# A change to a kernel

A Trainium2 kernel in Tile for eight cores. Each change is traced through the code before it is run; then its result is given, and at the end why.

## The inputs

From the reference program:

~~~python
D_MODEL = 2048
BATCH = 1
SEQ = 256
DEPTH = 2
GRID_W = 64
CTX_LEN = 256
HEAD_DIM = 128
GDN_HEADS = 8
NA_HEADS = 8
GDN_WIDTH = GDN_HEADS * HEAD_DIM
NA_WIDTH = NA_HEADS * HEAD_DIM
GDN_CONV = 5
GDN_CHUNK = 64
NA_KH = 8
NA_KW = 16
SC_CONV = 3
FFN_HIDDEN = -(-8 * D_MODEL // (3 * 256)) * 256
ROPE_THETA = 10000.0
NORM_EPS = 1e-6
EVEN_SEGS = (GDN_WIDTH, GDN_WIDTH, NA_WIDTH, NA_WIDTH, 2 * GDN_HEADS, 2 * GDN_HEADS, GDN_WIDTH, NA_WIDTH, GDN_WIDTH)
N_CTX_SEGS = 6
kernel_name = 'hybrid_gdn_natten_shortconv_dit'
_drawn_inputs = setup_float32
def setup_float32(seed: int = 0) -> dict:
    key = jax.random.key(0)
    ks = iter(jax.random.split(key, 32))
    n_even, n_odd = (DEPTH + 1) // 2, DEPTH // 2
    f32 = jnp.float32
    d = D_MODEL
    def normal(shape, scale):
        return jax.random.normal(next(ks), shape, f32) * scale
    def gain(shape):
        return 1.0 + normal(shape, 0.02)
    dt = jnp.exp(jax.random.uniform(next(ks), (n_even, 2, GDN_HEADS), f32,
                                    minval=math.log(1e-3), maxval=math.log(1e-1)))
    a_log = jnp.log(jax.random.uniform(next(ks), (n_even, 2, GDN_HEADS), f32, minval=1.0, maxval=16.0))
    mix_w = GDN_WIDTH + NA_WIDTH
    return {
        'x': normal((BATCH, SEQ, d), 1.0),
        'c': normal((BATCH, d), 1.0),
        'ctx': normal((BATCH, CTX_LEN, d), 1.0),
        'c_ctx': normal((d,), 1.0),
        'ada_w': normal((DEPTH, d, 6 * d), 0.5 * d ** -0.5),
        'ada_b': normal((DEPTH, 6 * d), 0.02),
        'norm_mix': gain((DEPTH, d)),
        'norm_ffn': gain((DEPTH, d)),
        'ffn_w_gate': normal((DEPTH, d, FFN_HIDDEN), d ** -0.5),
        'ffn_w_up': normal((DEPTH, d, FFN_HIDDEN), d ** -0.5),
        'ffn_w_down': normal((DEPTH, FFN_HIDDEN, d), FFN_HIDDEN ** -0.5),
        'final_norm': gain((d,)),
        'ev_w_in': normal((n_even, d, sum(EVEN_SEGS)), d ** -0.5),
        'ev_conv': normal((n_even, GDN_CONV, 3 * GDN_WIDTH), GDN_CONV ** -0.5),
        'ev_a_log': a_log,
        'ev_dt_bias': dt + jnp.log(-jnp.expm1(-dt)),
        'ev_gdn_norm': gain((n_even, HEAD_DIM)),
        'ev_rpb': normal((n_even, NA_HEADS, 2 * NA_KH - 1, 2 * NA_KW - 1), 0.1),
        'ev_w_out': normal((n_even, mix_w, d), mix_w ** -0.5),
        'od_w_in': normal((n_odd, d, 3 * d), d ** -0.5),
        'od_conv': normal((n_odd, SC_CONV, d), SC_CONV ** -0.5),
        'od_w_out': normal((n_odd, d, d), d ** -0.5),
    }
def setup_float32(seed=0):
    import zlib
    import numpy as np
    out = dict(_drawn_inputs(seed))
    spreads = {}
    factors = {'norm_mix': 4.565,
     'norm_ffn': 7.271,
     'final_norm': 2.784,
     'ev_gdn_norm': 8.0,
     'ev_rpb': 8.0}
    for name, (base, spread) in spreads.items():
        noise = np.random.default_rng([zlib.crc32(name.encode()), seed]).standard_normal(out[name].shape)
        drawn = base * np.exp(spread * noise) if base else spread * noise
        out[name] = jnp.asarray(drawn.astype(out[name].dtype))
    for name, factor in factors.items():
        out[name] = (out[name] * factor).astype(out[name].dtype)
    return out
def setup_inputs():
    return {k: jnp.asarray(v).astype(jnp.bfloat16) for k, v in setup_float32(0).items()}
~~~

## The kernel

This version passes the check below. Parts that the changes do not touch are left out, as marked.

~~~python
import math
import numpy as np
import concourse.bass as bass
from concourse import mybir
bf = mybir.dt.bfloat16
f32 = mybir.dt.float32
i32 = mybir.dt.int32
AF = mybir.ActivationFunctionType
ALU = mybir.AluOpType
AX = mybir.AxisListType
ALL = ("core_a", "core_b", "hbm")
G8 = [list(range(8))]
P = 128
D = 2048
EPS = 1e-6
XP = 132
LOADS_IN_FLIGHT = 2
def input_shard_spec():
    return {
        "norm_mix": (None, ALL),
        "norm_ffn": (None, ALL),
        "final_norm": (ALL,),
# ... lines 23 to 32 left out
def _bf16(a):
    import ml_dtypes
    return np.ascontiguousarray(a).astype(ml_dtypes.bfloat16)
def _constants():
# ... lines 37 to 50 left out
    for ch in range(64):
# ... lines 52 to 57 left out
    c["na_mask"] = _bf16(np.tile(np.where(win[::-1], 0.0, -1e30).astype(np.float32), (2, 4)))
    return c
class Chains:
    def __init__(self, t):
        self.t, self.cs, self.done = t, [], {}
    def add(self, prio, gen):
        self.cs.append(dict(p=prio, g=gen, r=0.0, need=[]))
    def run(self):
        while self.cs:
# ... lines 67 to 80 left out
            except StopIteration:
                self.cs.remove(c)
                continue
            if isinstance(v, list):
                c["need"] = v
            elif isinstance(v, float):
                c["r"] = max(c["r"], v)
            else:
                self.t += v[0]
                c["r"] = self.t + v[1]
                for n in v[2:]:
                    self.done[n] = c["r"]
def kernel(tc, ins, outs):
    nc = tc.nc
    ins = {k: v[:] for k, v in ins.items()}
    V, S, T, GP, SP = nc.vector, nc.scalar, nc.tensor, nc.gpsimd, nc.sync
    sync_dep = mybir.DependencyInfo(mybir.DependencyClass.Sync, mybir.DependencyReason.DATA)
    order_dep = mybir.DependencyInfo(mybir.DependencyClass.NoSync, mybir.DependencyReason.SCHED_ONLY)
    def behind(a, b):
        tc.add_manual_dep(a.ins, b.ins.name, order_dep, reason="order")
# ... lines 101 to 103 left out
    with ExitStack() as es:
# ... lines 105 to 107 left out
        pt = pg_stack.enter_context(tc.sbuf_pool(name="pt", bufs=2))
# ... lines 109 to 112 left out
        after = []
        def load(o, i):
            ins_ = SP.dma_start(out=o, in_=i)
            k = depth[0]
            if len(loads) >= k:
                tc.add_manual_dep(ins_.ins, loads[-k].ins.name, sync_dep, reason="pace")
            while after:
                tc.add_manual_dep(ins_.ins, after.pop().ins.name, sync_dep, reason="pace")
            loads.append(ins_)
            return ins_
        def mm_ps(name="mm"):
            return pp.tile([P, 512], f32, name=name, tag="mm", bufs=3)
        def g_ps(name="g", dt=f32):
            return pp.tile([P, 512 if dt == f32 else 1024], dt, name=name, tag="gg", bufs=3)
        def l_ps(name="l", dt=f32):
            return pp.tile([P, 512 if dt == f32 else 1024], dt, name=name, tag="lv", bufs=2)
        NB = dict(G=11, F=8, D=6)
        SHP = dict(G=[P, 2048], F=[P, 4 * 704], D=[P, D])
        hist = {k: [] for k in NB}
        pend = []
        class Ld:
            def __init__(self, tag, name, src, n=None, rows=P, width=None):
                self.tag, self.name, self.src, self.n, self.rows, self.width = tag, name, src, n, rows, width
                self.t, self.ret = None, False
                pend.append(self)
            def emit(self):
                t = pw.tile(SHP[self.tag], bf, name=self.name, tag=self.tag, bufs=NB[self.tag])
# ... lines 140 to 153 left out
            def __init__(self, f):
                self.emit = f
                pend.append(self)
        class Hold:
            def __init__(self):
                pend.append(self)
        def pump():
            while pend:
                ld = pend[0]
                if isinstance(ld, Hold):
                    return
                if ld.tag:
                    h = hist[ld.tag]
                    if len(h) >= NB[ld.tag] and not h[len(h) - NB[ld.tag]].ret:
                        return
                pend.pop(0).emit()
        def release(hold, ins_):
            after.append(ins_)
            pend.remove(hold)
            pump()
        def retire(lds):
            for ld in lds:
                ld.ret = True
            pump()
        alog = pd.tile([P, 2], bf, name="alog")
        dtb = pd.tile([P, 2], bf, name="dtb")
        xin, cin = ins["x"][0], ins["ctx"][0]
        xtok = {}
        def load_tok(T_):
            src = (xin, cin)[T_ // 2]
            xtok[T_] = Ld("G", f"tok{T_}", src[(T_ % 2) * P:(T_ % 2) * P + P, :])
# ... lines 185 to 188 left out
        def load_ada(l, s):
            return [Ld("G", f"ada{l}{s}{h}", aw[l].rearrange("(k p) n -> p k n", p=P)[:, h * 8:h * 8 + 8, bass.ds(pid * 256 + s * D, 256)], n=256) for h in range(2)]
        def wk(lds, kt):
            return lds[kt // 8].t[:, kt % 8, :]
        def load_cols256(name, src):
            return [Ld("G", f"{name}{h}", src[:, h * 8:h * 8 + 8], n=256) for h in range(2)]
        def load_gate_up(l):
            return {(nm, h): Ld("F", f"{nm}{l}{h}", ins["ffn_w_" + nm][l].rearrange("(k p) n -> p k n", p=P)[:, h * 4:h * 4 + 4, :], n=704)
                    for h in range(4) for nm in ("gate", "up")}
        def load_down(l):
            return [Ld("D", f"down{l}{j}", ins["ffn_w_down"][l, j * P:j * P + (P if j < 5 else 64), :], rows=P if j < 5 else 64) for j in range(6)]
        vrow = pd.tile([P, P], bf, name="vrow")
# ... lines 201 to 206 left out
        vrow2 = pd.tile([P, P], bf, name="vrow2")
        GP.memset(vrow2[:], 0.0)
        def small_loads():
            cv = ins["ev_conv"].flatten().rearrange("(a n) -> a n", n=1024)[:, bass.ds(pid * 128, 128)]
            SP.dma_start(out=vrow2[6:21, :], in_=cv)
            SP.dma_start(out=alog[:], in_=ins["ev_a_log"].flatten().unsqueeze(0).to_broadcast([P, 2]))
            SP.dma_start(out=dtb[:], in_=ins["ev_dt_bias"].flatten().unsqueeze(0).to_broadcast([P, 2]))
            SP.dma_start(out=vrow2[0:4, :], in_=ins["norm_ffn"].rearrange("l (q p) -> (l q) p", p=P))
            SP.dma_start(out=vrow2[4:6, :], in_=ins["final_norm"].rearrange("(q p) -> q p", p=P))
            SP.dma_start(out=vrow2[21:27, :], in_=ins["od_conv"][0].rearrange("t (q p) -> (t q) p", p=P))
        ones_f = pc.tile([P, P], f32, name="ones_f")
        GP.memset(ones_f[:], 1.0)
        zer_f = pd.tile([P, P], f32, name="zer_f")
        GP.memset(zer_f[:], 0.0)
        tri = pc.tile([P, 3 * P], f32, name="tri")
        triU, triL, identf = tri[:, 0:P], tri[:, P:2 * P], tri[:, 2 * P:3 * P]
        GP.affine_select(out=identf, in_=ones_f[:], pattern=[[1, P]], compare_op=ALU.is_equal, fill=0.0, base=0, channel_multiplier=-1)
        ident = pc.tile([P, P], bf, name="ident")
        V.tensor_copy(out=ident[:], in_=identf)
        mhalf = pc.tile([P, 4], f32, name="mhalf")
# ... lines 227 to 229 left out
        flip = pd.tile([P, P], bf, name="flip")
        GP.affine_select(out=flip[:, 0:64], in_=ones_f[:, 0:64], pattern=[[1, 64]], compare_op=ALU.is_equal, fill=0.0, base=-63, channel_multiplier=1)
        GP.affine_select(out=flip[:, 64:P], in_=ones_f[:, 64:P], pattern=[[1, 64]], compare_op=ALU.is_equal, fill=0.0, base=64 - 191, channel_multiplier=1)
        negm = pd.tile([P, 2, P], f32, name="negm")
        for d in range(2):
            GP.affine_select(out=negm[:, d, :], in_=zer_f[:], pattern=[[1 - 2 * d, P]], compare_op=ALU.is_ge, fill=-1e30, base=-1, channel_multiplier=2 * d - 1)
        ones_b = pc.tile([P, 2], bf, name="ones_b")
# ... lines 237 to 247 left out
        wab_t = pd.tile([P, 16, 32], bf, name="wab")
        Fn(lambda: small_loads())
        SEG = dict(ka=0, va=1024, kb=2048, vb=3072, qa=4128, qb=5152, za=6176)
        wseg = {}
        def load_seg(sg):
            wseg[sg] = Ld("G", "w_" + sg, wi[:, :, bass.ds(pid * P + SEG[sg], P)], n=P)
        lev = pd.tile([P, 7, 256], bf, name="lev")
        rope = pd.tile([P, 640], bf, name="rope")
        cosb, sinb, rotm = rope[:, 0:256], rope[:, 256:512], rope[:, 512:640]
        gn = pd.tile([P, P], bf, name="gn")
        namask = pd.tile([P, 256], bf, name="namask")
        biasm = pd.tile([P, 2, 256], bf, name="biasm")
        xown = pd.tile([P, 2, 256], bf, name="xown")
        def na_bias():
            rpb = ins["ev_rpb"]
            for r in range(4):
                b0 = rpb.offset + (7 - r) * 31 + 15 - 63
                src = bass.AP(rpb.tensor, b0, [[1, 64], [31, 4], [1, 64]])
                SP.dma_start(out=biasm[(r % 2) * 64:(r % 2) * 64 + 64, r // 2, :].rearrange("p (j k) -> p j k", k=64), in_=src)
            SP.dma_start(out=namask[:], in_=cst["na_mask"])
            SP.dma_start(out=gn[:], in_=ins["ev_gdn_norm"][0].unsqueeze(0).to_broadcast([P, P]))
            GP.tensor_tensor(out=biasm[:], in0=biasm[:], in1=namask[:].unsqueeze(1).to_broadcast([P, 2, 256]), op=ALU.add)
        def consts():
            SP.dma_start(out=rope[:], in_=cst["rope_b"])
            SP.dma_start(out=lev[:], in_=cst["lev"].rearrange("p (a b) -> p a b", b=256))
        load_seg("ka")
        pend.insert(ka_at, pend.pop())
        Fn(lambda: depth.__setitem__(0, LOADS_IN_FLIGHT))
# ... lines 276 to 281 left out
        for sg in ("qa", "vb", "za"):
# ... lines 283 to 301 left out
        def rsqrt_pool(v, n, name, add):
            y = pt.tile([P, n], f32, name="rp_y_" + name)
            a = pt.tile([P, n], f32, name="rp_a_" + name)
            V.tensor_scalar(out=a[:], in0=v, scalar1=add, scalar2=None, op0=ALU.add)
            GP.tensor_tensor(out=y[:], in0=a[:], in1=mhalf[:, 0:n], op=ALU.pow)
            return y
        def rsqrt(v, name, mul, add, n=1):
            y = pt.tile([P, n], f32, name="rs_y_" + name)
            a = pt.tile([P, n], f32, name="rs_a_" + name)
            w = pt.tile([P, n], f32, name="rs_w_" + name)
# ... lines 312 to 322 left out
            return y
        def hk(h, kt, c0, c1):
            return h[:, kt // 2, (kt % 2) * XP + c0:(kt % 2) * XP + c1]
        wz = pd.tile([P, 512], bf, name="wz")
        V.memset(wz[:], 0.0)
        def warm(n, lhsT, rhs):
            wps = g_ps("warm")
            for _ in range(n):
                T.matmul(wps[:, 0:rhs.shape[-1]], lhsT=lhsT, rhs=rhs, start=True, stop=True)
        warm(14, wz[:, 0:P], wz[:])
        ps = g_ps("vt_ps", bf)
        T.transpose(ps[:, 0:P], vrow[:], ident[:])
        vt = pc.tile([P, 60], f32, name="vt")
        V.tensor_copy(out=vt[:], in_=ps[:, 0:60])
        wz2 = pd.tile([P, 512], bf, name="wz2")
        V.tensor_scalar(out=wz2[:], in0=wz[:], scalar1=vt[:, 0:1], scalar2=None, op0=ALU.mult)
        warm(12, wz2[:, 0:P], wz2[:])
        csf = pd.tile([P, 2, 16], f32, name="csf")
        cs = pc.tile([P, 4, 16], bf, name="cs")
        S.activation(out=csf[:].rearrange("p a b -> p (a b)"), in_=vt[:, 0:32], func=AF.Silu)
        V.tensor_copy(out=cs[:, 0:2, :], in_=csf[:])
        V.tensor_tensor(out=cs[:, 2:4, :], in0=csf[:], in1=cs[:, 0:2, :], op=ALU.subtract)
        def adab_ap(l, s):
            b = 32 + (l * 6 + s) * 2
            return vt[:, b:b + 2]
        def ada_mm(w, ps_ap, rhs):
            for q in range(2):
                for kt in range(16):
                    mv = T.matmul(ps_ap[:, q, :], lhsT=wk(w, kt)[:, q * P:(q + 1) * P], rhs=rhs(kt), start=kt == 0, stop=kt == 15)
            return mv
        psa = mm_ps("ada0a")
        psc_ = psa[:, 0:8].rearrange("p (q v) -> p q v", v=4)
        psh_ = psa[:, 8:16].rearrange("p (q v) -> p q v", v=4)
        ada_mm(wsc1, psc_, lambda kt: cs[:, :, kt])
        ada_end = ada_mm(wsh1, psh_, lambda kt: cs[:, :, kt])
        e4 = pd.tile([P, 2, 4], f32, name="e4")
# ... lines 359 to 362 left out
        eall = pd.tile([P, 8, 8], f32, name="eall")
# ... lines 364 to 367 left out
        release(e1_hold, e4_last)
        retire(wsc1 + wsh1)
        shb = pd.tile([P, 8, 2, 2], bf, name="shb")
        def hx(kt, a=0, b=512):
            return h_t[kt // 4].t[:, kt % 4, a:b]
        junk = junk_t.t
        ssq = pd.tile([P, 4, 2], f32, name="ssq")
        last_evac = {}
        def stats(T_):
            src = xtok[T_].t
            i1 = S.activation(out=junk[:, 0:1152], in_=src[:, 0:1152], func=AF.Square, accum_out=ssq[:, T_, 0:1])
            i2 = V.scalar_tensor_tensor(out=junk[:, 1152:2048], in0=src[:, 1152:2048], scalar=1.0, in1=src[:, 1152:2048], op0=ALU.mult, op1=ALU.mult, accum_out=ssq[:, T_, 1:2])
            return i1, i2
        stats(2)
        behind(stats(3)[1], e4_last)
        r4 = pd.tile([P, 4], f32, name="r4")
        rball = pd.tile([P, 512], f32, name="rball")
        def row_r(v):
            ssv = pt.tile([P, 2], f32, name="ssv")
            c = slice(v * 2, v * 2 + 2)
            first = V.tensor_tensor(out=ssv[:], in0=ssq[:, c, 0], in1=ssq[:, c, 1], op=ALU.add)
            V.tensor_copy(out=r4[:, c], in_=rsqrt(ssv[:], "s", 1.0 / D, EPS, 2)[:])
            dgs = []
            for j in range(2):
                dgt = pt.tile([P, P], f32, name="dgr", bufs=4)
                V.tensor_scalar(out=dgt[:], in0=identf, scalar1=r4[:, v * 2 + j:v * 2 + j + 1], scalar2=None, op0=ALU.mult)
                dgs.append(dgt)
            def spread():
                rbp = g_ps("rbp")
                for j in range(2):
                    T.matmul(rbp[:, j * P:(j + 1) * P], lhsT=ones_f[:], rhs=dgs[j][:], start=True, stop=True)
                S.copy(out=rball[:, v * 256:v * 256 + 256], in_=rbp[:, 0:256])
            return first, spread
        for v, pair in ((1, (2, 3)), (0, (0, 1))):
            for b in range(4):
                if v == 0 and b == 2:
                    i1, i2 = stats(1)
                    behind(i1, last_evac["S"])
                    behind(i2, last_evac["V"])
                ps = (g_ps, l_ps)[b % 2]("hT", bf)
                for i, T_ in enumerate(pair):
                    for k4 in range(4):
                        hT_last = T.transpose(ps[:, k4 * 256 + i * P:k4 * 256 + (i + 1) * P], xtok[T_].t[:, (b * 4 + k4) * P:(b * 4 + k4 + 1) * P], ident[:])
                for k4 in range(4):
                    kt = b * 4 + k4
                    c0 = (kt % 2) * 4 + v
                    sc = eall[:, kt // 2, c0:c0 + 1]
                    o, i_ = hx(kt, v * 256, v * 256 + 256), ps[:, k4 * 256:(k4 + 1) * 256]
                    if b % 2 == 0:
                        last_evac["V"] = V.tensor_scalar(out=o, in0=i_, scalar1=sc, scalar2=None, op0=ALU.mult)
                    else:
                        last_evac["S"] = S.activation(out=o, in_=i_, func=AF.Copy, scale=sc)
            if v == 1:
                i1, i2 = stats(0)
                behind(i1, last_evac["S"])
                behind(i2, last_evac["V"])
                first, spread_c = row_r(1)
                behind(first, i2)
                V.tensor_copy(out=shb[:], in_=eall[:].rearrange("p r (q e) -> p r q e", e=4)[:, :, :, 2:4])
        spread_c()
        ps = g_ps("vt2_ps", bf)
        vt2_t = T.transpose(ps[:, 0:P], vrow2[:], ident[:])
        vt2 = pc.tile([P, 27], f32, name="vt2")
        V.tensor_copy(out=vt2[:], in_=ps[:, 0:27])
        dg = pd.tile([P, 15, P], bf, name="dg")
        for j in (0, 3, 6, 9, 12, 1, 4, 7, 10, 13, 2, 5, 8, 11, 14):
            behind(GP.tensor_scalar(out=dg[:, j, :], in0=ident[:], scalar1=vt2[:, 6 + j:7 + j], scalar2=None, op0=ALU.mult), ag_e)
        retire(list(xtok.values()) + [junk_t])
        ch = Chains(27.0)
        pads = {}
        for k, n in (("ka", 2), ("va", 2), ("qa", 1)):
            pads[k] = pd.tile([P, n, 260], bf, name="pad_" + k)
            GP.memset(pads[k][:, :, 0:2], 0.0)
            GP.memset(pads[k][:, :, 258:260], 0.0)
        qbT = pd.tile([P, 256], bf, name="qbT")
        kbT = pd.tile([P, 512], bf, name="kbT")
        vbT = pd.tile([P, 512], bf, name="vbT")
        zb = pd.tile([P, 256], bf, name="zb")
        def proj_chain():
            arr = dict(ka=27.0, va=30.0, kb=36.0, qb=39.0, qa=42.0, vb=45.0, za=48.0)
            for sg in ("ka", "va", "kb", "qb", "qa", "vb", "za"):
                yield arr[sg]
                n = 512 if sg in ("ka", "va", "kb", "vb") else 256
                ps = mm_ps("pj")
                for k in range(32 if sg == "ka" else 16):
                    kt = k % 16
                    c0, c1 = ((256, 512), (0, 256))[k // 16] if sg == "ka" else (0, n)
                    mv = T.matmul(ps[:, c0:c1], lhsT=wseg[sg].t[:, kt, :], rhs=hx(kt, c0, c1), start=kt == 0, stop=kt == 15)
                    if sg == "ka" and k == 9:
                        behind(mv, hT_last)
                    if sg == "ka" and k == 16:
                        behind(mv, vt2_t)
                    if kt % 2 == 1 and (k < 15 or 15 < k < 31):
                        yield ((c1 - c0) * 0.00103, 0.0)
                bps = ps[:, 256:258] if n == 256 else g_ps("bps")[:, 0:2]
                for kt in range(16):
                    T.matmul(bps, lhsT=wseg[sg].t[:, kt, :], rhs=shb[:, kt // 2, kt % 2, :], start=kt == 0, stop=kt == 15)
                bc_ = pt.tile([P, 2], f32, name="bcol")
                V.tensor_scalar(out=bc_[:], in0=bps, scalar1=128 ** -0.5 if sg == "qb" else 1.0, scalar2=None, op0=ALU.mult)
                tp = pt.tile([P, 512], f32, name="pjt", bufs=1)
                for v in reversed(range(n // 256)):
                    V.tensor_tensor(out=tp[:, v * 256:v * 256 + 256], in0=ps[:, v * 256:v * 256 + 256], in1=rball[:, v * 256:v * 256 + 256], op=ALU.mult)
                if sg == "za":
                    zth = pt.tile([P, 256], bf, name="zth", bufs=1)
                    V.tensor_scalar(out=tp[:, 0:256], in0=tp[:, 0:256], scalar1=bc_[:, 0:1], scalar2=None, op0=ALU.add)
                    S.activation(out=zth[:], in_=tp[:, 0:256], func=AF.Tanh, scale=0.5)
                    V.scalar_tensor_tensor(out=zb[:], in0=zth[:], scalar=1.0, in1=tp[:, 0:256], op0=ALU.add, op1=ALU.mult)
                else:
                    for v in reversed(range(n // 256)):
                        if sg in pads:
                            o = pads[sg][:, v, 2:258]
                            if sg == "ka":
                                V.tensor_scalar(out=o, in0=tp[:, v * 256:v * 256 + 256], scalar1=bc_[:, v:v + 1], scalar2=None, op0=ALU.add)
                                continue
                        else:
                            o = dict(kb=kbT, vb=vbT, qb=qbT)[sg][:, v * 256:v * 256 + 256]
                        S.activation(out=o, in_=tp[:, v * 256:v * 256 + 256], func=AF.Identity, bias=bc_[:, v:v + 1], scale=128 ** -0.5 if sg == "qb" else 1.0)
                retire([wseg[sg]])
                ch.done["p_" + sg] = ch.t + 1.5
                yield (n * 0.00103, 0.0)
            retire(h_t)
        gt = {}
        pidv = V.partition_id()
        beta = pd.tile([P, 4, 2], f32, name="beta")
        nbeta = pd.tile([P, 4, 2], f32, name="nbeta")
        g8 = pd.tile([P, 4, 2], f32, name="g8")
        gc = pd.tile([P, 16], f32, name="gc")
        egc = pd.tile([P, 8], f32, name="egc")
        ekd = pd.tile([P, 8], f32, name="ekd")
        egl = pd.tile([P, 8], f32, name="egl")
        Es = {gi: pd.tile([P, 4, P], bf, name=f"Es{gi}") for gi in range(2)}
        Ei = pd.tile([P, 4, P], bf, name="Ei")
        eq = pd.tile([P, 4, P], bf, name="eq")
        idb4 = ident[:].unsqueeze(1).to_broadcast([P, 4, P])
        def gate_chain():
            yield 28.0
            pab = l_ps("pab")[:, 0:192].rearrange("p (g n) -> p g n", n=32)
            for g in range(4):
                for kt in range(16):
                    T.matmul(pab[:, g, :], lhsT=hx(kt, g * P, g * P + P), rhs=wab_t[:, kt, :], start=kt == 0, stop=kt == 15)
            for v in range(2):
                for kt in range(16):
                    T.matmul(pab[:, 4 + v, :], lhsT=shb[:, kt // 2, kt % 2, v:v + 1].to_broadcast([P, P]), rhs=wab_t[:, kt, :], start=kt == 0, stop=kt == 15)
            row_r(0)[1]()
            ab6 = pd.tile([P, 6, 4], f32, name="ab6")
            abv = pd.tile([P, 4, 4], f32, name="abv")
            V.tensor_copy(out=ab6[:].unsqueeze(3), in_=pab.rearrange("p g (a h) -> p g a h", h=8)[:, :, :, bass.ds(pidv, 1)])
            V.tensor_tensor(out=abv[:], in0=ab6[:, 0:4, :], in1=r4[:].unsqueeze(2).to_broadcast([P, 4, 4]), op=ALU.mult)
            V.tensor_tensor(out=abv[:].rearrange("p (v g) n -> p v g n", g=2), in0=abv[:].rearrange("p (v g) n -> p v g n", g=2),
                            in1=ab6[:, 4:6, :].unsqueeze(2).to_broadcast([P, 2, 2, 4]), op=ALU.add)
            nea = pd.tile([P, 2], f32, name="nea")
            V.tensor_tensor(out=g8[:], in0=abv[:, :, 0:2], in1=dtb[:].unsqueeze(1).to_broadcast([P, 4, 2]), op=ALU.add)
            S.activation(out=g8[:], in_=g8[:], func=AF.Softplus)
            S.activation(out=nea[:], in_=alog[:], func=AF.Exp)
            S.activation(out=beta[:], in_=abv[:, :, 2:4], func=AF.Tanh, scale=0.5)
            V.tensor_scalar(out=nea[:], in0=nea[:], scalar1=-1.0, scalar2=None, op0=ALU.mult)
            V.tensor_tensor(out=g8[:], in0=g8[:], in1=nea[:].unsqueeze(1).to_broadcast([P, 4, 2]), op=ALU.mult)
            V.tensor_scalar(out=beta[:], in0=beta[:], scalar1=0.5, scalar2=0.5, op0=ALU.mult, op1=ALU.add)
            V.tensor_scalar(out=nbeta[:], in0=beta[:], scalar1=-1.0, scalar2=None, op0=ALU.mult)
            yield (2.4, 3.2)
            pgc = g_ps("pgc")
            gcp = pgc[:, 0:8].rearrange("p (t d) -> p t d", d=2)
            for d in range(2):
                T.matmul(gcp[:, :, d], lhsT=(triU, triL)[d], rhs=g8[:, :, d], start=True, stop=True)
            T.matmul(pgc[:, 8:16], lhsT=ones_f[:], rhs=g8[:].rearrange("p t d -> p (t d)"), start=True, stop=True)
            V.tensor_copy(out=gc[:], in_=pgc[:, 0:16])
            gdif = pd.tile([P, 8], f32, name="gdif")
            V.tensor_tensor(out=gdif[:], in0=gc[:, 8:16], in1=gc[:, 0:8], op=ALU.subtract)
            S.activation(out=egc[:], in_=gc[:, 0:8], func=AF.Exp)
            S.activation(out=ekd[:], in_=gdif[:], func=AF.Exp)
            S.activation(out=egl[:], in_=gc[:, 8:16], func=AF.Exp)
            yield (0.5, 0.2)
            for gi in (1, 0):
                pg = g_ps("pg")
                for j in range(4):
                    n = gi * 4 + j
                    T.matmul(pg[:, j * P:(j + 1) * P], lhsT=g8[:].rearrange("p t d -> p (t d)")[:, n:n + 1].to_broadcast([P, P]),
                             rhs=(triU, triL)[n % 2], start=True, stop=True)
                df = pt.tile([P, 512], f32, name="df", bufs=2)
                for j in range(4):
                    n = gi * 4 + j
                    V.scalar_tensor_tensor(out=df[:, j * P:(j + 1) * P], in0=pg[:, j * P:(j + 1) * P], scalar=gc[:, n:n + 1],
                                           in1=negm[:, n % 2, :], op0=ALU.subtract, op1=ALU.min)
                S.activation(out=Es[gi][:].rearrange("p a b -> p (a b)"), in_=df[:], func=AF.Exp)
                if gi == 0:
                    S.activation(out=eq[:].rearrange("p a b -> p (a b)"), in_=pg[:], func=AF.Exp)
                    GP.tensor_tensor(out=Ei[:], in0=Es[0][:], in1=idb4, op=ALU.add)
                yield (1.0, 1.8, f"E{gi}")
        def gather(pairs, a2a=()):
            both = list(pairs) + list(a2a)
            with tc.collective(replica_groups=G8, shared_outs=[o for o, _ in both], sems=len(both)) as cc:
                inc = []
                for k, (o, i) in enumerate(both):
                    if k < len(pairs):
                        inc.append(cc.remote_dma_broadcast_einops(o, i, remote_sem=cc.sems[k], repeat="R p f -> S p R f"))
                    else:
                        inc.append(cc.remote_dma_broadcast_einops(o, i, remote_sem=cc.sems[k], rearrange="R p S f -> S p R f"))
                for k, (o, _) in enumerate(both):
                    cc.wait_inc(cc.sems[k], inc[k], acquire=[o])
        def conv_mm(sg):
            si = ("ka", "va", "qa").index(sg)
            n = 512 if sg != "qa" else 256
            py = g_ps("py")
            for tap in range(5):
                T.matmul(py[:, 0:n], lhsT=dg[:, tap * 3 + si, :], rhs=pads[sg][:, :, tap:tap + 256], start=tap == 0, stop=tap == 4)
            return py
        def conv_step(sg):
            n = 512 if sg != "qa" else 256
            py = conv_mm(sg)
            th = pt.tile([P, 512], f32, name="th", bufs=1)
            S.activation(out=th[:, 0:n], in_=py[:, 0:n], func=AF.Tanh, scale=0.5)
            o = pd.tile([P, n], bf, name="s2_" + sg)
            V.scalar_tensor_tensor(out=o[:], in0=th[:, 0:n], scalar=1.0, in1=py[:, 0:n], op0=ALU.add, op1=ALU.mult)
            return o
        def normed(sg, name, post, res):
# ... lines 583 to 586 left out
            sq = pt.tile([P, 512], bf, name="sq", bufs=1)
            S.activation(out=sq[:, 0:n], in_=s2[:], func=AF.Square)
            yield (n * 0.0026, 2.0)
            pn = g_ps("pn")
            for t in range(nt):
                T.matmul(pn[:, 256 + t:257 + t], lhsT=sq[:, t * P:(t + 1) * P], rhs=ones_b[:, 0:1], start=True, stop=True)
            T.matmul(pn[:, 0:256], lhsT=rotm, rhs=s2[:, 0:256], start=True, stop=True)
            vn = pt.tile([P, nt], f32, name=f"vn{nt}")
# ... lines 595 to 597 left out
            for j in range(nt):
                dgt = pt.tile([P, P], f32, name="dgr", bufs=4)
                V.tensor_scalar(out=dgt[:], in0=identf, scalar1=rk[:, j:j + 1], scalar2=post, op0=ALU.mult, op1=ALU.mult)
                dgs.append(dgt)
            a1 = pt.tile([P, 256], bf, name="rp1", bufs=1)
            a2 = pt.tile([P, 256], bf, name="rp2", bufs=1)
# ... lines 604 to 606 left out
            yield (0.25, 2.8, "n2_" + sg)
            pb = g_ps("bc")
            for j in range(nt):
                T.matmul(pb[:, j * P:(j + 1) * P], lhsT=ones_f[:], rhs=dgs[j][:], start=True, stop=True)
            o = pd.tile([P, n], bf, name=name)
# ... lines 612 to 618 left out
        def nts(gi, lv):
            o = pd.tile([P, 4, P], bf, name="nts", tag=f"nts{gi}", bufs=2)
            (V if lv < 2 else GP).tensor_tensor(out=o[:].rearrange("p (t d) n -> p t (d n)", d=2), in0=NT[gi][:].rearrange("p (t d) n -> p t (d n)", d=2),
                             in1=lev[:, lv, :].unsqueeze(1).to_broadcast([P, 2, 256]), op=ALU.mult)
            return o
        def xtile(gi, nm):
            return pd.tile([P, 4, P], bf, name=nm, tag=f"{nm}{gi}", bufs=2)
        kr = pd.tile([P, 512], bf, name="kr")
        kkp = {}
        rho = pd.tile([P, 4], f32, name="rho")
        rinv = pd.tile([P, 4], f32, name="rinv")
        vk = pd.tile([P, 4], f32, name="vk")
        nbr2 = pd.tile([P, 4, 2], f32, name="nbr2")
        br = pd.tile([P, 4, 2], f32, name="br")
        nbr = pd.tile([P, 4, 2], f32, name="nbr")
        ekr = pd.tile([P, 8], f32, name="ekr")
        def kk_of(gi):
            ps = g_ps(f"kk{gi}")
            for t in range(2):
                c = slice(gi * 256 + t * P, gi * 256 + (t + 1) * P)
                T.matmul(ps[:, t * P:(t + 1) * P], lhsT=kr[:, c], rhs=kr[:, c], start=True, stop=True)
            kkp[gi] = ps
            pk = ps.bitcast(bf) if hasattr(ps, "bitcast") else ps[:].bitcast(bf)
            for t in range(2):
                T.transpose(pk[:, 512 + t * P:512 + (t + 1) * P], kr[:, gi * 256 + t * P:gi * 256 + (t + 1) * P], ident[:])
            k_tok[gi] = pd.tile([P, 2, P], bf, name=f"ktok{gi}")
            S.copy(out=k_tok[gi][:].rearrange("p a b -> p (a b)"), in_=pk[:, 512:768])
        def kn_chain():
            yield ["p_ka"]
            py = conv_mm("ka")
            th = pt.tile([P, 512], f32, name="th", bufs=1)
            sq = pt.tile([P, 512], bf, name="sq", bufs=1)
            sx_ = pd.tile([P, 256], bf, name="s2x")
# ... lines 652 to 660 left out
            yield (0.3, 0.4)
            pn = g_ps("pn")
            for t in (2, 3, 0, 1):
                T.matmul(pn[:, 256 + t:257 + t], lhsT=sq[:, t * P:(t + 1) * P], rhs=ones_b[:, 0:1], start=True, stop=True)
            T.matmul(pn[:, 0:256], lhsT=rotm, rhs=sx_[:], start=True, stop=True)
            V.tensor_scalar(out=vk[:], in0=pn[:, 256:260], scalar1=4.0 * EPS, scalar2=None, op0=ALU.add)
            rc = pt.tile([P, 4], f32, name="rc")
            V.reciprocal(out=rc[:], in_=vk[:])
            V.tensor_tensor(out=nbr2[:], in0=nbeta[:], in1=rc[:].unsqueeze(2).to_broadcast([P, 4, 2]), op=ALU.mult)
            a1 = pt.tile([P, 256], bf, name="rp1", bufs=1)
            a2 = pt.tile([P, 256], bf, name="rp2", bufs=1)
# ... lines 672 to 686 left out
        def k_chain(gi):
            yield [f"E{gi}", "n2" if gi else "kT"]
            NT[gi] = pd.tile([P, 4, P], bf, name=f"NT{gi}")
# ... lines 690 to 694 left out
            yield (0.0, 2.4 if gi else 3.4)
            pN = g_ps("pN", bf)
            for j in range(4):
                T.transpose(pN[:, j * P:(j + 1) * P], n0[:, j, :], ident[:])
            X, XT = xtile(gi, "X"), xtile(gi, "XT")
# ... lines 700 to 702 left out
            Kg[gi] = pd.tile([P, 4, P], bf, name=f"Kg{gi}")
            kd[gi] = pd.tile([P, 4, P], bf, name=f"kd{gi}")
            yield (0.3, 1.8)
            for lv in range(1, 7):
                py = l_ps("py")
                for j in range(4):
                    T.matmul(py[:, j * P:(j + 1) * P], lhsT=Ns[:, j, :], rhs=X[:, j, :], start=True, stop=True)
                Y = pt.tile([P, 4, P], bf, name="Y", bufs=3)
# ... lines 711 to 714 left out
                if lv < 5:
                    kg_ = S.activation(out=Kg[gi][:, lv - 1, :], in_=k_tok[gi][:, (lv - 1) // 2, :], func=AF.Copy, scale=egc[:, n:n + 1])
                    if lv > 1:
                        behind(kg_, xt_last)
                if lv in (5, 6):
                    for jj in (lv * 2 - 10, lv * 2 - 9):
                        m_ = gi * 4 + jj
                        kd_ = V.tensor_scalar(out=kd[gi][:, jj, :], in0=k_tok[gi][:, jj // 2, :], scalar1=ekr[:, m_:m_ + 1], scalar2=None, op0=ALU.mult)
                        behind(kd_, y_last)
                yield (0.27, 1.2)
                Xn, XTn = xtile(gi, "X"), xtile(gi, "XT")
                if lv < 6:
                    pz = mm_ps("pz")
                    for j in range(4):
                        T.matmul(pz[:, j * P:(j + 1) * P], lhsT=XT[:, j, :], rhs=Y[:, j, :], start=True, stop=True)
                    S.copy(out=Xn[:].rearrange("p a b -> p (a b)"), in_=pz[:])
                pzt = l_ps("pzt")
                for j in range(4):
                    T.matmul(pzt[:, j * P:(j + 1) * P], lhsT=Y[:, j, :], rhs=XT[:, j, :], start=True, stop=True)
                xt_last = S.copy(out=XTn[:].rearrange("p a b -> p (a b)"), in_=pzt[:])
                X, XT = Xn, XTn
                yield (0.53, 1.0)
            yield [f"v{gi}"]
            pw_ = l_ps("pw")
            for j in range(4):
                T.matmul(pw_[:, j * P:(j + 1) * P], lhsT=Kg[gi][:, j, :], rhs=XT[:, j, :], start=True, stop=True)
            wT[gi] = pd.tile([P, 4, P], bf, name=f"wT{gi}")
            S.copy(out=wT[gi][:].rearrange("p a b -> p (a b)"), in_=pw_[:])
            pu = l_ps("pu")
            for j in range(4):
                T.matmul(pu[:, j * P:(j + 1) * P], lhsT=XT[:, j, :], rhs=v_tok[gi][:, j // 2, :], start=True, stop=True)
            u[gi] = pd.tile([P, 4, P], f32, name=f"u{gi}")
# ... lines 747 to 749 left out
        def v_chain():
# ... lines 751 to 753 left out
            yield ["rho"]
            pv = g_ps("pv", bf)
            for T_ in range(4):
                T.transpose(pv[:, T_ * P:(T_ + 1) * P], s2[:, T_ * P:(T_ + 1) * P], ident[:])
            for gi in (1, 0):
                v_tok[gi] = pd.tile([P, 2, P], bf, name=f"vtok{gi}")
# ... lines 760 to 762 left out
        qd = pd.tile([P, 4, P], bf, name="qd")
        AT = pd.tile([P, 4, P], bf, name="AT")
        def q_chain():
# ... lines 766 to 769 left out
            GP.tensor_tensor(out=qd[:].rearrange("p (t d) n -> p t d n", d=2), in0=eq[:].rearrange("p (t d) n -> p t d n", d=2),
                             in1=qT[:].rearrange("p (t n) -> p t n", n=P).unsqueeze(2).to_broadcast([P, 2, 2, P]), op=ALU.mult)
            pkq = g_ps("pkq")
            for t in range(2):
                T.matmul(pkq[:, t * P:(t + 1) * P], lhsT=kr[:, t * P:(t + 1) * P], rhs=qT[:, t * P:(t + 1) * P], start=True, stop=True)
# ... lines 775 to 778 left out
        gz = pd.tile([P, 2, P], f32, name="gz")
        def z_chain():
            yield ["p_za"]
            pz_ = g_ps("pzz", bf)
            for t in range(2):
                T.transpose(pz_[:, t * P:(t + 1) * P], zb[:, t * P:(t + 1) * P], ident[:])
            V.scalar_tensor_tensor(out=gz[:], in0=pz_[:, 0:256].rearrange("p (t n) -> p t n", n=P), scalar=0.5 * math.sqrt(P),
                                   in1=gn[:].unsqueeze(1).to_broadcast([P, 2, P]), op0=ALU.mult, op1=ALU.mult)
            yield (0.15, 0.6, "z")
        yna = pd.tile([P, 256], bf, name="yna")
        def na_chain():
            vb_tok = pd.tile([P, 4, P], bf, name="vb_tok")
            pT = pd.tile([P, 4, 256], bf, name="pT")
            yield ["p_qb"]
            prs = []
            for qt in range(2):
                ps = g_ps("sc")
                T.matmul(ps[:], lhsT=qbT[:, qt * P:(qt + 1) * P], rhs=kbT[:], start=True, stop=False)
                T.matmul(ps[:, 0:256], lhsT=flip[:], rhs=biasm[:, qt, :], start=False, stop=True)
                nmx = pt.tile([P, 1], f32, name="nmx")
                V.tensor_reduce(out=nmx[:], in_=ps[:], axis=AX.X, op=ALU.max, negate=True)
                pr_ = pt.tile([P, 512], bf, name="prob")
                sm = pt.tile([P, 1], f32, name="smx")
# ... lines 802 to 807 left out
            for qt in range(2):
                pt_ = g_ps("ppT", bf)
                for kt in range(4):
                    T.transpose(pt_[:, kt * P:(kt + 1) * P], prs[qt][:, kt * P:(kt + 1) * P], ident[:])
                S.copy(out=pT[:, :, qt * P:(qt + 1) * P], in_=pt_[:, 0:512].rearrange("p (k n) -> p k n", n=P))
                yield (0.3, 0.0)
            yield ["p_vb"]
            pv = g_ps("pvb", bf)
            for t in range(4):
                T.transpose(pv[:, t * P:(t + 1) * P], vbT[:, t * P:(t + 1) * P], ident[:])
            S.copy(out=vb_tok[:].rearrange("p a b -> p (a b)"), in_=pv[:, 0:512])
            yield (0.3, 0.0)
            yield (0.0, 0.9)
            po = g_ps("po")
            for kt in range(4):
                T.matmul(po[:, 0:256], lhsT=vb_tok[:, kt, :], rhs=pT[:, kt, :], start=kt == 0, stop=kt == 3)
# ... lines 824 to 826 left out
        ygd = pd.tile([P, 256], bf, name="ygd")
        def scan_chain():
# ... lines 829 to 831 left out
            for step in range(4):
# ... lines 833 to 835 left out
                for d in range(2):
                    t = (step % 2) if d == 0 else 1 - (step % 2)
                    j = t * 2 + d
                    vn = pd.tile([P, P], bf, name=f"vn{d}{step}")
# ... lines 840 to 849 left out
                for d in range(2):
# ... lines 851 to 855 left out
                    sb = pd.tile([P, P], bf, name=f"Sb{d}{step}")
                    sf = pt.tile([P, P], f32, name=f"Sf{d}")
# ... lines 858 to 868 left out
            vo = pt.tile([P, 2], f32, name="vo")
# ... lines 870 to 885 left out
            yt = pt.tile([P, 2, P], bf, name="yt")
# ... lines 887 to 893 left out
        ada_res = {l: pc.tile([P, 12], f32, name=f"ada_v{l}") for l in range(2)}
        def ada_seg(l, s, w):
            ps = g_ps("adar")
            pv = ps[:, 0:4].rearrange("p (q v) -> p q v", v=2)
            ada_mm(w, pv, lambda kt: cs[:, 0:3:2, kt])
            res = ada_res[l][:, s * 2:s * 2 + 2]
            V.tensor_reduce(out=res, in_=pv, axis=AX.X, op=ALU.add)
            V.tensor_tensor(out=res, in0=res, in1=adab_ap(l, s), op=ALU.add)
            retire(w)
            return res
        ada0 = {}
        xT = pc.tile([P, 2, 2, P], bf, name="xT")
        def ada_chain():
            yield 52.0
            ps = g_ps("xT_ps", bf)
            for q in range(2):
                for t in range(2):
                    T.transpose(ps[:, t * 256 + q * P:t * 256 + (q + 1) * P], xown[:, t, q * P:(q + 1) * P], ident[:])
            S.copy(out=xT[:].rearrange("p a b c -> p (a b c)"), in_=ps[:, 0:512])
# ... lines 913 to 924 left out
        def scale_vec(sc, norm_col, name):
            s_ = pc.tile([P, 2], f32, name=name)
            V.scalar_tensor_tensor(out=s_[:], in0=sc, scalar=1.0, in1=norm_col, op0=ALU.add, op1=ALU.mult)
            return s_
# ... lines 929 to 934 left out
        pt = es.enter_context(tc.sbuf_pool(name="pt2", bufs=2, reuse_waits="tile"))
        pf = es.enter_context(tc.sbuf_pool(name="pf", bufs=1, reuse_waits="tile"))
        flip5 = [0]
        def ps5(name):
            flip5[0] += 1
            return mm_ps(name) if flip5[0] % 5 < 3 else l_ps(name)
        def prescale(xprev, g, s_, name):
            sg = pf.tile([P, 2], f32, name="sg_" + name)
            V.tensor_tensor(out=sg[:], in0=g, in1=s_, op=ALU.mult)
            sx = []
            for t in range(2):
                o = pf.tile([P, 2, P], f32, name=f"sx{t}", tag=f"sx{t}", bufs=2)
                for q in range(2):
                    GP.tensor_scalar(out=o[:, q, :], in0=xprev(t)[:, q, :], scalar1=s_[:, q:q + 1], scalar2=None, op0=ALU.mult)
                sx.append(o)
            return sg, sx
        def residual(t, ps_q, g, xprev, name, pre, sh):
            sg, sx = pre
            xs = pf.tile([P, 2, XP], bf, name=f"xs{t}", tag="xs", bufs=2)
            V.memset(xs[:, :, P:XP], 0.0)
            if sh is not None:
                V.tensor_copy(out=xs[:, :, P:P + 1], in_=sh.unsqueeze(2))
            xn = pf.tile([P, 2, P], f32, name=name)
            for q in range(2):
                V.scalar_tensor_tensor(out=xs[:, q, 0:P], in0=ps_q[q], scalar=sg[:, q:q + 1], in1=sx[t][:, q, :], op0=ALU.mult, op1=ALU.add)
            for q in range(2):
                V.scalar_tensor_tensor(out=xn[:, q, :], in0=ps_q[q], scalar=g[:, q:q + 1], in1=xprev[:, q, :], op0=ALU.mult, op1=ALU.add)
            return xn, xs
# ... lines 963 to 979 left out
        def norm_gather(t, xc, xs, name, defer=False):
            sq = pf.tile([P, 2, P], bf, name="sqx", tag="sqx", bufs=2)
# ... lines 982 to 985 left out
            st = pf.tile([P, 1], f32, name="stx", tag="stx", bufs=2)
            V.tensor_copy(out=st[:], in_=ps[:, 0:1])
            h = pf.tile([P, 8, 2 * XP], bf, name="h_" + name, tag="hall", bufs=2)
            sa = pf.tile([P, 8, 1], f32, name="sa", tag="sa", bufs=2)
# ... lines 990 to 994 left out
        def row_scale(name, t, hold=None):
            h, sa, _ = nrm[name, t]
            v = pf.tile([P, 1], f32, name="rsv", tag="rsv", bufs=2)
# ... lines 998 to 1001 left out
            dgt = pf.tile([P, P], f32, name="dgt", tag="dgt", bufs=1)
# ... lines 1003 to 1005 left out
            rb = pf.tile([P, P], f32, name="rb", tag="rb", bufs=2)
            V.tensor_copy(out=rb[:], in_=ps[:, 0:P])
            nrm[name, t][2] = rb
        def hk(name, t, kt, n=P + 1):
            return nrm[name, t][0][:, kt // 2, (kt % 2) * XP:(kt % 2) * XP + n]
# ... lines 1011 to 1018 left out
        def ffn(l, gu, down, hn, g2, xprev, name, s_, sh, then, between=None, hold=None):
            pre = prescale(xprev, g2, s_, name)
            act = pf.tile([P, 2, 6, P], bf, name="act", tag="act", bufs=1)
            GP.memset(act[64:P, :, 5, :], 0.0)
            for t in range(2):
                row_scale(hn, t, hold if t == 0 else None)
                for m in range(6):
# ... lines 1026 to 1032 left out
                    tgu = pt.tile([P, 2, P], f32, name="tgu")
                    bi = pt.tile([P, 1], f32, name="bi")
# ... lines 1035 to 1042 left out
            def collect(t):
                ps = ps5("rs")
                for r in range(8):
                    rr[t, "mm"] = T.matmul(ps[:, 0:256], lhsT=ident[:], rhs=rr[t][:, r, :], start=r == 0, stop=r == 7)
                x_, xs = residual(t, [ps[:, q * P:(q + 1) * P] for q in range(2)], g2, xprev(t), f"{name}{t}", pre, sh)
                return x_, then(t, x_, xs)
            res = []
            held = []
            for t in range(2):
                ri = pf.tile([P, 8, 256], bf, name=f"ri{t}", tag="ri", bufs=2)
# ... lines 1053 to 1066 left out
                ro = pf.tile([P, 8, 256], bf, name=f"ro{t}", tag="ro", bufs=2)
# ... lines 1068 to 1071 left out
            def last():
                x_, held = collect(1)
                gather(held)
                res.append(x_)
                return rr[1, "mm"]
            return res, last
        sM1 = scale_vec(ada1[1], vt[:, 58:60], "sM1")
        def ada_late(s):
            def f():
                ada1[s] = ada_seg(1, s, wada1[s])
            return f
# ... lines 1083 to 1085 left out
        yo = [pf.tile([P, 256], bf, name=f"yo{q}") for q in range(2)]
        pr = [pf.tile([P, 258], f32, name=f"od_p{q}") for q in range(2)]
        ob = [pf.tile([P, 256], f32, name=f"od_b{q}") for q in range(2)]
        ya2 = [pf.tile([P, 8, 256], bf, name=f"yb{i}") for i in range(2)]
# ... lines 1090 to 1092 left out
        acc = [pf.tile([P, 256], f32, name=f"od_a{q}") for q in range(2)]
        for t in range(2):
            row_scale("m1", t)
            for q in range(2):
# ... lines 1097 to 1108 left out
                tm = pt.tile([P, 2, P], f32, name="od_t")
# ... lines 1110 to 1131 left out
        ot = [pf.tile([P, D], bf, name=f"ot{t}") for t in range(2)]
        eps_t = pf.tile([P, 1], f32, name="eps_t")
        GP.memset(eps_t[:], EPS)
        def finish(t):
            fa = nrm["fin", t][0]
            rf = pf.tile([P, 1], f32, name=f"rf{t}")
# ... lines 1138 to 1150 left out
        def tail(t, x_, xs):
            return norm_gather(t, x_, xs, "fin", True)
# ... lines 1153 to 1157 left out
~~~

## The check

Each version is built for the chip and then run in the instruction-level simulator with its race detector on. The run must end, and the outputs must be finite and agree with the reference within bounds. A version can fail by a data race, a semaphore race, a deadlock, NaN or inf, wrong values, a read of memory that it has not written, or a refusal by the build. The simulator fills memory that was never written with NaN and refuses most reads of bytes that still belong to an earlier tile. Tile gives a tile its slot at its first write; tiles of one tag take their slots in the order in which the code first writes them, while other ready work may be reordered; a deadlock over slots is found when the kernel is built.

## Change 1, to the kernel above

~~~diff
--- before.py
+++ after.py
@@ -393,7 +393,7 @@
                 V.tensor_scalar(out=dgt[:], in0=identf, scalar1=r4[:, v * 2 + j:v * 2 + j + 1], scalar2=None, op0=ALU.mult)
                 dgs.append(dgt)
             def spread():
-                rbp = g_ps("rbp")
+                rbp = l_ps("rbp")
                 for j in range(2):
                     T.matmul(rbp[:, j * P:(j + 1) * P], lhsT=ones_f[:], rhs=dgs[j][:], start=True, stop=True)
                 S.copy(out=rball[:, v * 256:v * 256 + 256], in_=rbp[:, 0:256])
@@ -425,7 +425,7 @@
                 behind(first, i2)
                 V.tensor_copy(out=shb[:], in_=eall[:].rearrange("p r (q e) -> p r q e", e=4)[:, :, :, 2:4])
         spread_c()
-        ps = g_ps("vt2_ps", bf)
+        ps = l_ps("vt2_ps", bf)
         vt2_t = T.transpose(ps[:, 0:P], vrow2[:], ident[:])
         vt2 = pc.tile([P, 27], f32, name="vt2")
         V.tensor_copy(out=vt2[:], in_=ps[:, 0:27])
@@ -448,17 +448,31 @@
             for sg in ("ka", "va", "kb", "qb", "qa", "vb", "za"):
                 yield arr[sg]
                 n = 512 if sg in ("ka", "va", "kb", "vb") else 256
+                if sg == "ka":
+                    tpk = pt.tile([P, 512], f32, name="pjt", bufs=1)
+                    for v in (1, 0):
+                        ps = mm_ps("pj")
+                        for kt in range(16):
+                            mv = T.matmul(ps[:, 0:256], lhsT=wseg[sg].t[:, kt, :], rhs=hx(kt, v * 256, v * 256 + 256), start=kt == 0, stop=kt == 15)
+                            if v == 1 and kt == 9:
+                                behind(mv, hT_last)
+                            if kt % 2 == 1:
+                                yield (0.26, 0.0)
+                        for kt in range(16):
+                            T.matmul(ps[:, 256:257], lhsT=wseg[sg].t[:, kt, :], rhs=shb[:, kt // 2, kt % 2, v:v + 1], start=kt == 0, stop=kt == 15)
+                        tp = tpk[:, v * 256:v * 256 + 256]
+                        V.tensor_tensor(out=tp, in0=ps[:, 0:256], in1=rball[:, v * 256:v * 256 + 256], op=ALU.mult)
+                        V.tensor_scalar(out=pads[sg][:, v, 2:258], in0=tp, scalar1=ps[:, 256:257], scalar2=None, op0=ALU.add)
+                    retire([wseg[sg]])
+                    ch.done["ka_x"] = ch.t
+                    ch.done["p_ka"] = ch.t + 1.5
+                    yield (0.3, 0.0)
+                    continue
                 ps = mm_ps("pj")
-                for k in range(32 if sg == "ka" else 16):
-                    kt = k % 16
-                    c0, c1 = ((256, 512), (0, 256))[k // 16] if sg == "ka" else (0, n)
-                    mv = T.matmul(ps[:, c0:c1], lhsT=wseg[sg].t[:, kt, :], rhs=hx(kt, c0, c1), start=kt == 0, stop=kt == 15)
-                    if sg == "ka" and k == 9:
-                        behind(mv, hT_last)
-                    if sg == "ka" and k == 16:
-                        behind(mv, vt2_t)
-                    if kt % 2 == 1 and (k < 15 or 15 < k < 31):
-                        yield ((c1 - c0) * 0.00103, 0.0)
+                for kt in range(16):
+                    T.matmul(ps[:, 0:n], lhsT=wseg[sg].t[:, kt, :], rhs=hx(kt, 0, n), start=kt == 0, stop=kt == 15)
+                    if kt % 2 == 1 and kt < 15:
+                        yield (n * 0.00103, 0.0)
                 bps = ps[:, 256:258] if n == 256 else g_ps("bps")[:, 0:2]
                 for kt in range(16):
                     T.matmul(bps, lhsT=wseg[sg].t[:, kt, :], rhs=shb[:, kt // 2, kt % 2, :], start=kt == 0, stop=kt == 15)
@@ -476,9 +490,6 @@
                     for v in reversed(range(n // 256)):
                         if sg in pads:
                             o = pads[sg][:, v, 2:258]
-                            if sg == "ka":
-                                V.tensor_scalar(out=o, in0=tp[:, v * 256:v * 256 + 256], scalar1=bc_[:, v:v + 1], scalar2=None, op0=ALU.add)
-                                continue
                         else:
                             o = dict(kb=kbT, vb=vbT, qb=qbT)[sg][:, v * 256:v * 256 + 256]
                         S.activation(out=o, in_=tp[:, v * 256:v * 256 + 256], func=AF.Identity, bias=bc_[:, v:v + 1], scale=128 ** -0.5 if sg == "qb" else 1.0)
@@ -500,7 +511,7 @@
         eq = pd.tile([P, 4, P], bf, name="eq")
         idb4 = ident[:].unsqueeze(1).to_broadcast([P, 4, P])
         def gate_chain():
-            yield 28.0
+            yield ["ka_x"]
             pab = l_ps("pab")[:, 0:192].rearrange("p (g n) -> p g n", n=32)
             for g in range(4):
                 for kt in range(16):
~~~

### Trace

1. The hunks in order.
 - `spread()`: `rbp` moves from tag "gg" (3 PSUM banks) to tag "lv" (2 banks).
 - `vt2_ps`: also moves from "gg" to "lv", as a bf16 [P, 1024] tile of one bank.
 - `proj_chain`, "ka" branch: two half projections, v = 1 then v = 0. Each has its own "mm" bank, with the bias product in column 256 of that bank. `tpk` takes tag "pjt". The results go to `pads["ka"]`. `ka_x` and `p_ka` are set in `ch.done`. The edge `behind(mv, vt2_t)` goes.
 - `proj_chain`, other segments: the loop is reduced to 16 matmuls over `ps[:, 0:n]`.
 - The old "ka" arm of the evacuation loop is removed.
 - `gate_chain`: the first yield changes from `28.0` to `["ka_x"]`.

2. Bank size for the "lv" moves. `rbp` is f32 [P, 512], which is 2048 bytes. `vt2_ps` is bf16 [P, 1024], also 2048 bytes. Each is one bank, so the tag's slot size does not change.

3. Slot order in "lv". The hT loop takes `l_ps` for b = 1 and 3 of each pair, four tiles, each evacuated by `S.activation`. Then come `rbp` (v = 1), `vt2_ps`, `pab`, and the `rbp` made inside `gate_chain` while `pab` is still live. Could `pab` and that second `rbp` block each other? With two slots, `pab` replaces the first `rbp`, which is freed by `S.copy(out=rball...)`. The second `rbp` replaces `vt2_ps`, which is freed by `V.tensor_copy(out=vt2[:]...)`. Neither release waits on `pab`. The suspicion closes on those two evacuations.

4. Legality of the ka bank. The first group writes `ps[:, 0:256]` with start at kt = 0 and stop at kt = 15. The second group then writes `ps[:, 256:257]`, again with start at kt = 0. The Trainium skill's PSUM page says that a `first_mm` matmul clears the written bits of the whole bank in its quadrants, but not the data. The first group is complete by then: its 16 matmuls are issued earlier on the tensor queue, and matmuls complete in program order. So columns 0 to 255 keep their sums.

5. Operands of the evacuation. `V.tensor_tensor(out=tp, in0=ps[:, 0:256], in1=rball[...])` has one PSUM and one SBUF tensor input. The following `V.tensor_scalar(... in0=tp, scalar1=ps[:, 256:257] ...)` has an SBUF input and an f32 [P, 1] scalar in PSUM. The Trainium skill limits a VectorE instruction to one PSUM tensor input, and pointer scalars do not count. All operands start at partition 0. Both forms are legal.

6. Slots for the ka halves. Two "mm" tiles out of three are used, each freed after its `tensor_scalar`. `tpk` takes "pjt" with bufs=1. The next user is `tp` of "va", whose first write comes after the `tensor_scalar` of v = 0. No cycle shows here. `pads["ka"][:, v, 2:258]` has two v entries of 260 columns, so both halves fit.

7. The removed edge `behind(mv, vt2_t)` was a NoSync ordering hint. The data path of `vt2` still runs through transpose, copy and `dg`, tracked by tile accesses. Nothing is lost for correctness.

8. Who writes `rball`? It is a [P, 512] f32 tile. Its one printed writer is `S.copy(out=rball[:, v * 256:v * 256 + 256], in_=rbp[:, 0:256])` inside `spread`. The calls are:
 - `first, spread_c = row_r(1)`, then `spread_c()` before the chains. This writes columns 256 to 511.
 - `row_r(0)[1]()` in `gate_chain`, after the `pab` matmuls. This writes columns 0 to 255.
 The code from the declaration of `rball` through `gate_chain` is printed without a gap, and the v = 0 pass of the hT loop has no `row_r` call.

9. Who reads `rball` first after the change? In the ka branch:
 - First trip, v = 1: `rball[:, 256:512]`, written by `spread_c()`. Good.
 - Second trip, v = 0: `rball[:, 0:256]`. This needs `row_r(0)` to have been traced already.

10. When does `gate_chain` reach `row_r(0)`? Its first statement is now `yield ["ka_x"]`. In `Chains.run` a list becomes `c["need"] = v`. The selection lines of `run` are partly left out, but the yielded names are keys of `self.done`, the dict that timed tuples also fill. `ch.done["ka_x"] = ch.t` is set only after the `for v in (1, 0)` loop has ended, so after the v = 0 `V.tensor_tensor` has been traced. Between kt = 15 of v = 0 and that instruction there is the final in-loop yield, where another chain may run, but the gate chain's need is still unmet there.

11. The old order for comparison. The gate chain was ready at 28.0, and the old ka loop started at 27.0 and advanced about 0.26 per pair of matmuls over 14 yields, ending near 30.7. The gate chain could be traced among those yields, so `row_r(0)` came before the old read of `rball[:, 0:256]`. The new need reverses that: the write of columns 0 to 255 is now traced strictly after the ka read.

12. Could Tile repair the order? Tile derives dependencies from the order in which the code traces accesses. With the read first and the write later, the `S.copy` of v = 0 becomes a write after read and is held behind the ka multiply. The multiply has no producer for columns 0 to 255. Reordering of ready work cannot put that write ahead of the read. The slot of `rball` exists since `spread_c()`, so the instruction has an address, but those 1024 bytes per partition hold nothing written by this tile.

13. What the read meets. Either fresh bytes filled with NaN, or bytes last owned by another tile. Both are the same kind of fault: `tp` for v = 0 multiplies by data never written. If only the values were noticed, NaN would pass through `pads["ka"][:, 0, 2:258]` into `conv_mm("ka")` and on.

14. Remaining places. `r4[:, 0:2]` is also produced by `row_r(0)`, but its reader in `gate_chain` comes after that call, so it is in order. The shortened loop for other segments writes `ps[:, 0:n]` as 16 accumulating matmuls, unchanged for them. "va" can be traced after `ka_x`, and its v = 0 read of `rball` needs the gate chain first, but any fault there would come later than ka's.

15. Weighing. The bank moves, the shared ka bank, the scalar in PSUM and the slots all close. One fault remains and holds on every schedule: `rball[:, 0:256]` is read by the ka v = 0 multiply before its only writer, which now waits on `ka_x`. No cyclic wait forms, since tracing simply goes on. The expected first failure is a read of never-written memory, with NaN downstream as the nearest alternative label.

Verdict before the run: it reads memory that it has not written, or goes out of bounds (chance of passing: 3 in 100).

### Result

The version read memory that it had not written, or went out of bounds.

~~~text
concourse.bass_interp.WorkerFailure: Worker process crashed during simulation: 1 (exit code 1), 2 (exit code 1), 3 (exit code 1), 4 (exit code 1), 5 (exit code 1), 6 (exit code 1), 7 (exit code 1), 8 (exit code 1)
Worker 1 raised RuntimeError: Attempt to read data for sbuf tensor rball_313 (id: 51) accessed memory that's uninitialized
(The other workers' errors are in this exception's `raised`, and on stderr.)
~~~

## Trying a fix

Steps 8 to 12 found this fault: `rball_313` is the `rball` whose columns 0 to 255 only `row_r(0)[1]()` fills, behind the need `ka_x`. A repair must trace that call before ka's v = 0 multiply. The same slip threatens `kn_chain`: clocks alone order its read of `nbeta`, and likely `ekd`, after the gate writes.

~~~diff
--- before.py
+++ after.py
@@ -461,4 +461,6 @@
                         for kt in range(16):
                             T.matmul(ps[:, 256:257], lhsT=wseg[sg].t[:, kt, :], rhs=shb[:, kt // 2, kt % 2, v:v + 1], start=kt == 0, stop=kt == 15)
+                        if v == 0:
+                            row_r(0)[1]()
                         tp = tpk[:, v * 256:v * 256 + 256]
                         V.tensor_tensor(out=tp, in0=ps[:, 0:256], in1=rball[:, v * 256:v * 256 + 256], op=ALU.mult)
@@ -520,5 +522,4 @@
                 for kt in range(16):
                     T.matmul(pab[:, 4 + v, :], lhsT=shb[:, kt // 2, kt % 2, v:v + 1].to_broadcast([P, P]), rhs=wab_t[:, kt, :], start=kt == 0, stop=kt == 15)
-            row_r(0)[1]()
             ab6 = pd.tile([P, 6, 4], f32, name="ab6")
             abv = pd.tile([P, 4, 4], f32, name="abv")
@@ -548,5 +549,5 @@
             S.activation(out=ekd[:], in_=gdif[:], func=AF.Exp)
             S.activation(out=egl[:], in_=gc[:, 8:16], func=AF.Exp)
-            yield (0.5, 0.2)
+            yield (0.5, 0.2, "gc")
             for gi in (1, 0):
                 pg = g_ps("pg")
@@ -656,5 +657,5 @@
             S.copy(out=k_tok[gi][:].rearrange("p a b -> p (a b)"), in_=pk[:, 512:768])
         def kn_chain():
-            yield ["p_ka"]
+            yield ["p_ka", "gc"]
             py = conv_mm("ka")
             th = pt.tile([P, 512], f32, name="th", bufs=1)
~~~

The multiply now follows its `S.copy` in the trace, and `r4[:, 0:2]` is written before the gate chain starts. In "lv" the order becomes `rbp`, `vt2_ps`, `rbp`, `pab`, each freed by its own copy. The name `gc` keeps `kn_chain` behind the gate results without a cycle, since the gate needs only `ka_x`. The risk left is a changed interleaving of the later chains over the three "gg" banks, or a left-out reader that relied on the old clock. Chance of passing: 80 in 100.

The patched version passed the check.

The pass confirms that tracing `row_r(0)[1]()` before ka's v = 0 multiply cures the read; the patched version was not run on a chip. The printed `nbeta` read needs only the gate's first part; that the need is for `gc`, set after the second, rests on a guess at `kn_chain`'s left-out lines. It was not tested alone, and adds order that the message does not call for: `conv_mm("ka")` now waits in the trace for the gate's second part. For the `nbeta` read alone, a need for the gate's first part placed after `yield (0.3, 0.4)` would do.

## Why change 1 failed

Tile derives dependencies from the accesses in the order in which the code traces them. A copy traced after its reader becomes a write after read and cannot supply the value.

In the earlier kernel `yield 28.0` let the gate chain run among the ka yields, and both 256-column multiplies by `rball` came after them.

A chip would be harmed: ka's v = 0 half would be scaled by leftover SBUF bytes (not run).

The trace in hindsight. Steps 8 to 10 and 12 decided it: one writer per half of `rball`, and the v = 0 half gated on `ka_x`, which is set after its reader.

Step 11 is false in "ending near 30.7". The condition `(k < 15 or 15 < k < 31)` yields at seven odd k in each half, 14 in all; 256 * 0.00103 is 0.26368, so the sum is 3.69 and the clock from 27.0 reaches about 30.69 only if no other chain advances it. Once the gate chain runs among them, its `yield (2.4, 3.2)` adds 2.4, giving about 33.1.

Step 10 rested on the partly omitted `run`. The result settles that the read came without a written source.

To carry over. When a chain's start is changed from a time to a named event, list every tile that chain writes and check that each reader of those bytes is still traced after the write; that the event is set only lets the chain start.
